# A change to a kernel

A Trainium2 kernel in raw Bass. Each change is traced through the code before it is run; then its result is given, and at the end why.

## The inputs

From the reference program:

~~~python
D_MODEL = 1024
BATCH = 1
SEQ = 1024
DEPTH = 1
DEC_BATCH = 8
DEC_SEQ = 1
PAST_LEN = 2048
PAGE_SIZE = 128
HEAD_DIM = 64
NSA_HEADS = 8
NSA_GROUPS = 2
HPG = NSA_HEADS // NSA_GROUPS
ROT_DIM = HEAD_DIM // 4
ROPE_THETA = 500000.0
CMP_BLK = 32
CMP_STRIDE = 16
CMP_HID = HEAD_DIM
SLC_BLK = 64
N_SEL = 16
WINDOW = 512
Q_BLK = 128
HG_HEADS = 4
HG_FDIM = 128
HG_IDIM = 128
HG_CHUNK = 64
D_FF = 2816
CONV_W = 3
EPS = 1e-6
NEG = -1e30
NSA_WIDTH = NSA_HEADS * HEAD_DIM
KV_WIDTH = NSA_GROUPS * HEAD_DIM
HG_FWIDTH = HG_HEADS * HG_FDIM
HG_IWIDTH = HG_HEADS * HG_IDIM
IN_SPLITS = (NSA_WIDTH, KV_WIDTH, KV_WIDTH, KV_WIDTH, KV_WIDTH, KV_WIDTH, KV_WIDTH, 3 * NSA_HEADS,
             HG_FWIDTH, HG_FWIDTH, HG_IWIDTH, HG_IWIDTH, D_MODEL, D_MODEL)
N_IN = sum(IN_SPLITS)
kernel_name = 'nsa_hgrn2_gated_hybrid_step'
~~~

The reference program's inputs, by name, type and shape:

~~~text
x_prompt: float32 [1, 1024, 1024]
x_sample: float32 [8, 1, 1024]
cache_cmp_k: float32 [1, 160, 128, 2, 64]
cache_cmp_v: float32 [1, 160, 128, 2, 64]
cache_slc_k: float32 [1, 160, 128, 2, 64]
cache_slc_v: float32 [1, 160, 128, 2, 64]
cache_win_k: float32 [1, 8, 512, 2, 64]
cache_win_v: float32 [1, 8, 512, 2, 64]
state_hgrn: float32 [1, 8, 4, 128, 128]
state_ffn_conv: float32 [1, 8, 2, 2816]
page_table: int32 [8, 16]
c_prompt: float32 [1, 1024]
c_sample: float32 [8, 1024]
ada_w: float32 [1, 1024, 6144]
ada_b: float32 [1, 6144]
norm_attn: float32 [1, 1024]
norm_ffn: float32 [1, 1024]
w_in: float32 [1, 1024, 5400]
q_gain: float32 [1, 64]
k_gain: float32 [1, 3, 64]
cmp_w1: float32 [1, 2, 2048, 64]
cmp_w2: float32 [1, 2, 64, 64]
cmp_pe: float32 [1, 2, 32, 64]
hg_lb: float32 [2, 512]
hg_norm: float32 [1, 128]
w_br_nsa: float32 [1, 512, 1024]
w_br_hg: float32 [1, 512, 1024]
w_out: float32 [1, 1024, 1024]
w_up: float32 [1, 1024, 5632]
conv_w: float32 [1, 3, 2816]
conv_b: float32 [1, 2816]
w_down: float32 [1, 2816, 1024]
~~~

## The kernel

This version passes the check below. Parts that the changes do not touch are left out, as marked.

~~~python
import math
import numpy as np
import concourse.bass as bass
import concourse.mybir as mybir
F32 = mybir.dt.float32
F32R = mybir.dt.float32r
BF16 = mybir.dt.bfloat16
I32 = mybir.dt.int32
U32 = mybir.dt.uint32
U8 = mybir.dt.uint8
ALU = mybir.AluOpType
ACT = mybir.ActivationFunctionType
AX = mybir.AxisListType
P = 128
D = 1024
KT = D // P
SEQ = 1024
NB = 8
TOK = SEQ + NB
TT = SEQ // P
CH = TOK // 3
HD = 64
NH = 8
# ... lines 24 to 40 left out
FT = DFF // P
# ... lines 42 to 52 left out
class Chain:
    def __init__(self, sem):
        self.sem, self.base, self.n, self.per = sem, 0, 0, None
    def link(self, eng, ins):
        self.n += 1
        ins.then_inc(self.sem, 1)
        eng.wait_ge(self.sem, self.base + self.n)
    def enter(self, i, per):
        self.before = self.base + self.n
        self.base, self.n, self.per = self.before + i * per, 0, per
# ... lines 63 to 68 left out
    add = np.zeros((P, 2, P), np.float32)
# ... lines 70 to 126 left out
    s.work, s.work_short = region("work", 26416)
# ... lines 128 to 130 left out
    s.add = sb("add", [P, 2, P], BF16)
# ... lines 132 to 142 left out
    s.psall = nc.alloc_psum_tensor("psall", [P, 8 * 512], F32)
    s.ps = [s.psall[:, 512 * i:512 * (i + 1)] for i in range(8)]
    s.stage_sems = []
    def sem(name):
        s.stage_sems.append(nc.alloc_semaphore(name))
        return s.stage_sems[-1]
    s.sem = sem
# ... lines 150 to 163 left out
def wait(eng, sem, value):
    if not isinstance(value, int) or value > 0:
        eng.wait_ge(sem, value)
# ... lines 167 to 170 left out
def view(t, start, *shape):
    n = 1
    for x in shape:
        n *= x
    v = t[:, start:start + n]
    if len(shape) == 1:
        return v
    names = "abcd"[:len(shape)]
    return v.rearrange(f"p ({' '.join(names)}) -> p {' '.join(names)}", **dict(zip(names, shape)))
# ... lines 180 to 185 left out
def product(pe, out, w, x, first, last):
    pe.matmul(out, w[0], x[0], start=first, stop=False)
    pe.matmul(out, w[0], x[1], start=False, stop=False)
    return pe.matmul(out, w[1], x[0], start=False, stop=last)
class Norm:
    def __init__(self, s, name, A, shift, t, lo, sq, logs, rstd, part, banks):
        self.s, self.A, self.shift, self.t, self.lo = s, A, shift, t, lo
        self.sq, self.logs, self.rstd, self.part, self.banks = sq, logs, rstd, part, banks
        self.squared, self.summed, self.rstd_ready = (s.sem(f"{name}_{x}") for x in ("squared", "summed", "rstd"))
        self.scaled, self.hi_ready, self.ready = (s.sem(f"{name}_{x}") for x in ("scaled", "hi", "ready"))
    def square(self, act, k):
        wait(act, self.summed, k - 1)
        act.activation(self.sq[k % 2], self.s.xT[:, k, :], ACT.Square).then_inc(self.squared, 1)
    def sum(self, pe, k):
        pe.wait_ge(self.squared, k + 1)
        for c in range(3):
            last = pe.matmul(self.s.ps[self.banks[c]][:, 0:CH], self.s.ones[:, :], self.sq[k % 2][:, c * CH:(c + 1) * CH],
                             start=(k == 0), stop=(k == KT - 1))
        last.then_inc(self.summed, 1)
    def root(self, act):
        s = self.s
        act.wait_ge(self.summed, KT)
        for c in range(3):
            last = act.activation(self.logs[:, c * CH:(c + 1) * CH], s.ps[self.banks[c]][:, 0:CH], ACT.Ln,
# ... lines 210 to 219 left out
    def scale_and_take_low(self, v):
        s, ch, t = self.s, self.s.dve_chain, self.t
        dec = slice(SEQ, TOK)
        part = self.part
        ch.link(v, v.tensor_tensor(part, s.xT[:, :, dec], self.A[:, :, 1:NB + 1], ALU.mult))
        ch.link(v, v.tensor_tensor(part, part, bc(self.rstd[:, dec].unsqueeze(1), (P, KT, NB)), ALU.mult))
        ch.link(v, v.tensor_tensor(t[:, :, dec], part, s.mod[:, self.shift:self.shift + KT, 1:NB + 1], ALU.add))
        ch.link(v, high(v, s.hT[:, :, dec], t[:, :, dec]))
        ch.link(v, low(v, self.lo[:, :, dec], t[:, :, dec], s.hT[:, :, dec]))
# ... lines 229 to 238 left out
def stage_modulation(nc, s, T, norm, projections):
# ... lines 240 to 257 left out
    with nc.Block() as block:
        @block.sync
        def _(sp):
# ... lines 261 to 264 left out
            for n in range(PANELS):
                wait(sp, panel_used, n - 3)
# ... lines 267 to 276 left out
        def _(act):
# ... lines 278 to 291 left out
            for g in range(1, NGRP, 2):
# ... lines 293 to 295 left out
                act.activation(s.xT[:, 4 * half:4 * half + 4, t * P:t * P + n],
                               view(s.ps[2 + g % 4], 0, 4, P)[:, :, 0:n], ACT.Copy).then_inc(evac_a, 1)
# ... lines 298 to 304 left out
        def _(pe):
# ... lines 306 to 357 left out
            pe.sem_inc(ada_done, 1)
        @block.vector
        def _(v):
# ... lines 361 to 368 left out
            def take_rows(b):
                v.wait_ge(panel_used, 2 * b + 2)
                wait(v, summed, b - 1)
# ... lines 372 to 379 left out
            v.nop().then_inc(evac_v, 1)
# ... lines 381 to 397 left out
    ch = s.dve_chain
    ch.link(v, v.tensor_scalar(A[:, :, :], s.mod[:, scale:scale + KT, :], 1.0, None, ALU.add))
    ch.link(v, v.tensor_tensor(A[:, :, :], A[:, :, :], bc(s.vec[:, gain:gain + KT].unsqueeze(2), (P, KT, 9)), ALU.mult))
class TokenMajorWeights:
    def __init__(self, s, T):
        self.groups = ((C_Q, 512), (C_KC, 384), (C_VS, 408), (C_HI, 512))
        home, short = (s.work, s.ring), (s.work_short, s.ring_short)
        self.raw = [view(home[g % 2], 4096, KT, w) for g, (_, w) in enumerate(self.groups)]
        self.hi, self.lo = ([short[g % 2](at, KT, w) for g, (_, w) in enumerate(self.groups)] for at in (0, 4096))
# ... lines 407 to 409 left out
    def load(self, eng, g):
        c, w = self.groups[g]
# ... lines 412 to 418 left out
def stage_token_major(nc, s, T, weights, norm):
    groups, raw, w_hi, w_lo, w_loaded = weights.groups, weights.raw, weights.hi, weights.lo, weights.loaded
    cut, split = weights.cut, weights.split
# ... lines 422 to 436 left out
    with nc.Block() as block:
        @block.gpsimd
        def _(pool):
            weights.take_low(pool, 1)
            for g in (2, 3):
                pool.wait_ge(mm, (g - 1) * NT)
                weights.load(pool, g)
                weights.take_low(pool, g)
        @block.sync
        def _(sp):
            weights.load(sp, 1)
# ... lines 448 to 476 left out
        def _(pe):
# ... lines 478 to 494 left out
            for u in range(UNITS):
                g, t = u // NT, u % NT
                n, w = rows_of(t), groups[g][1]
# ... lines 498 to 502 left out
                if u == 0:
                    for k in range(KT):
                        pe.wait_ge(norm.ready, k + 1)
                        for first in range(n_psum):
                            cols = slice(first * P, (first + 1) * P)
                            last = product(pe, s.ps[first][:, 0:w], (s.hT[:, k, cols], s.xT_r[:, k, cols]),
# ... lines 509 to 515 left out
                for k in range(KT):
                    last = product(pe, s.ps[u % n_psum][0:n, 0:w], (s.hT[:, k, cols], s.xT_r[:, k, cols]),
# ... lines 518 to 521 left out
        def _(act):
            ch = s.act_chain
            def evacuate(u):
# ... lines 525 to 528 left out
                if g == 0:
                    src = view(s.ps[6 + u % 2], 0, HPG, P)[:, :, 0:n]
                    act.activation(s.qT[:, :, cols], src, ACT.Copy).then_inc(turn_read, 1)
                else:
                    dst = s.ksT if g == 1 else s.kwT
                    act.activation(dst[:, cols], s.ps[6 + u % 2][:, 0:n], ACT.Copy).then_inc(turn_read, 1)
            norm.take_high(act)
            for u in range(UNITS):
# ... lines 537 to 540 left out
                if g == 3:
                    ch.link(act, act.activation(s.vhi[0:n, t, :], ps[0:n, :], ACT.Copy))
                    act.nop().then_inc(act_free, 1)
                    act.nop().then_inc(copied, 1)
# ... lines 545 to 551 left out
                elif g == 1:
                    if u >= NT + 3:
                        act.wait_ge(sent[u % 3], 16 * 3 * ((u - NT) // 3))
                    act.activation(qn[u % 3][0:n, P:2 * P], ps[0:n, P:2 * P], ACT.Copy)
                    act.activation(sq[u % 2][0:n, 0:384], ps[0:n, 0:384], ACT.Square).then_inc(squared, 1)
                else:
                    act.activation(s.vkv[0:n, t, :, :], ps[0:n, 0:512].rearrange("p (a c) -> p a c", a=2)[:, :, 0:P],
                                   ACT.Copy)
# ... lines 560 to 562 left out
                act.nop().then_inc(act_free, 1)
                act.nop().then_inc(copied, 1)
# ... lines 565 to 572 left out
        def _(v):
# ... lines 574 to 579 left out
            weights.take_high(v, 1)
            for u in range(3 * NT):
                if u in (NT + 6, 2 * NT + 6):
                    v.wait_ge(mm, (u // NT) * NT)
                    weights.take_high(v, u // NT + 1)
# ... lines 585 to 611 left out
                v.nop().then_inc(dve_free, 1)
# ... lines 613 to 627 left out
                v.nop().then_inc(normed, 1)
            for u in range(3 * NT, UNITS):
                v.nop().then_inc(dve_free, 1)
def stage_compress(nc, s, T):
# ... lines 632 to 673 left out
    with nc.Block() as block:
# ... lines 675 to 700 left out
        def _(pe):
# ... lines 702 to 711 left out
            def turn(q, a, n):
                pe.wait_ge(*((prompt_in[a], 16) if isinstance(q, int) and q == 0 else (rows_in[a], 16 * q)))
                for bank in range(4):
                    wait(pe, evac_a if bank % 2 else evac_v, 2 * (2 * q + a - 1) + bank // 2 + 1)
# ... lines 716 to 719 left out
            def mix(q, a, n):
                pe.wait_ge(evac_a, 2 * (2 * q + a) + 2)
                pe.wait_ge(evac_v, 2 * (2 * q + a) + 2)
                wait(pe, summed, 2 * q + a - 1)
# ... lines 724 to 727 left out
            def make(q, a, n):
                m = n - 1
                pe.wait_ge(gelu, 2 * q + a + 1)
                wait(pe, placed, 2 * q + a - 1)
# ... lines 732 to 740 left out
        def evacuate(eng, copy, done, banks):
            def run(q, a, n):
                wait(eng, mixed, 2 * q + a - 1)
# ... lines 744 to 753 left out
        def _(act):
            act.wait_ge(pe_terms, 1)
            def lift_gelu(q, a, n):
                m = n - 1
                act.wait_ge(mixed, 2 * q + a + 1)
                wait(act, summed, 2 * q + a - 1)
# ... lines 760 to 763 left out
                wait(act, made, 2 * q + a - 1)
                act.activation(act_h[a][0:HD, :, 0:m], hid[a][0:HD, :, 0:m], ACT.Gelu_apprx_tanh).then_inc(gelu, 1)
            act.wait_ge(pe_read, 2)
            pipeline(act, evacuate(act, lambda o, i: act.activation(o, i, ACT.Copy), evac_a, (1, 3)), lift_gelu, nothing)
        @block.vector
        def _(v):
# ... lines 770 to 778 left out
            def add(q, a, n):
                m = n - 1
                v.wait_ge(lift, 2 * q + a + 1)
                wait(v, gelu, 2 * q + a - 1)
# ... lines 783 to 807 left out
        self.last = first + self.n - 1
# ... lines 809 to 854 left out
def stage_prompt_attention(nc, s, T):
# ... lines 856 to 872 left out
    both = [view(s.psall, 1024 * i, NG, 512) for i in range(3)]
# ... lines 874 to 879 left out
    added, summed, rooted = s.sem("a_added"), s.sem("a_summed"), s.sem("a_rooted")
# ... lines 881 to 887 left out
    with nc.Block() as block:
# ... lines 889 to 903 left out
        def _(pool):
# ... lines 905 to 907 left out
            for b in branches:
                for i in range(1, b.n):
                    p = b.first + i
                    pool.wait_ge(exped, p + 1)
                    if i == 1:
                        wait(pool, summed, b.index - 1)
                    else:
                        pool.wait_ge(added, adds_of[b.index] + i - 1)
                    pool.tensor_tensor(acc[b.index % 2], prob[(p - 1) % 3] if i == 1 else acc[b.index % 2],
                                       prob[p % 3], ALU.add).then_inc(added, 1)
            pool.wait_ge(window_out, 32)
        @block.tensor
        def _(pe):
# ... lines 921 to 991 left out
            def values(b, i):
                p = b.first + i
                pe.wait_ge(exped, p + 1)
                if i == 0:
                    wait(pe, combined, b.index - 1)
# ... lines 997 to 1002 left out
            def close(b):
# ... lines 1004 to 1006 left out
                wait(pe, added, adds_of[b.index] + b.n - 1)
# ... lines 1008 to 1024 left out
        def _(act):
            ch = s.act_chain
            def cut_queries(b):
                if b.rank >= 2:
                    act.wait_ge(scored, branches[3 * (b.rank - 2) + 2].last + 1)
                act.activation(q_hi[b.rank % 2], s.qT[:, :, b.t * P:(b.t + 1) * P], ACT.Copy).then_inc(q_cut, 1)
            def exponents(b, i):
# ... lines 1032 to 1034 left out
                if p >= 3:
# ... lines 1036 to 1039 left out
                    else:
                        act.wait_ge(added, adds_of[w.index] + max(1, k))
                act.activation(prob[p % 3][0:n], both[slot_of["pair", b.index, i] % 3][0:n],
                               ACT.Exp).then_inc(exped, 1)
            def invert(b):
                ps = both[slot_of["close", b.index, 0] % 3]
                wait(act, combined, b.index)
                act.wait_ge(gated, b.index + 1)
                act.activation(gate, ps[:, 1, :], ACT.Copy)
# ... lines 1049 to 1054 left out
            for i in range(3):
                act.activation(k_hi[i], k_raw[i], ACT.Copy).then_inc(k_cut, 1)
# ... lines 1057 to 1067 left out
        def _(v):
# ... lines 1069 to 1083 left out
            def list_rows(b):
                m, r = most[b.index % 2], rows[b.index % 2]
                raw = s.gates[:, b.t, :].rearrange("p (g j c) -> p g j c", g=NG, c=3)[:, :, :, b.kind]
                wait(v, turned, b.index - 1)
# ... lines 1088 to 1142 left out
def stage_decode_attention(nc, s, T):
    ROWS = NB * NH
# ... lines 1145 to 1174 left out
    S = s.psall[:, 4 * 512:6 * 512]
# ... lines 1176 to 1186 left out
    with nc.Block() as block:
# ... lines 1188 to 1215 left out
        def _(pe):
# ... lines 1217 to 1311 left out
            weights = lambda tiles, n, i, b: tiles[:, n * P + i * ROWS + b * NH:n * P + i * ROWS + b * NH + 32]
            for b in range(NB):
# ... lines 1314 to 1322 left out
                for k in (3, 0, 1, 2):
                    pe.matmul(O[quad(k), b, :], weights(win_prT, k % 2, k // 2, b), win_vals[b][:, k, :],
                              start=first and k == 3, stop=False, skip_group_check=True)
            for b in range(NB):
                pe.wait_ge(buf_in[b % BUFS], 16 * (b // BUFS + 3))
                for y in range(2):
                    for i in range(2):
                        for k in range(4):
                            last = pe.matmul(O[quad(k), b, :], weights(prT, 4 * y + k, i, b),
# ... lines 1332 to 1349 left out
        def _(act):
            ch = s.act_chain
            exps = [0]
            def exp_rows(weights, bias, total, new):
                exps[0] += 1
                act.wait_ge(v_to_a, exps[0])
                ch.link(act, act.activation(weights, weights, ACT.Exp, bias=bias, accum_out=total))
                if new is not None:
                    ch.link(act, act.activation(new, new, ACT.Exp, bias=bias))
                act.nop().then_inc(a_to_v, 1)
            copy = lambda o, i: act.activation(o, i, ACT.Copy)
# ... lines 1361 to 1369 left out
        def _(v):
# ... lines 1371 to 1383 left out
            def compressed_rows():
# ... lines 1385 to 1387 left out
                v.nop().then_inc(v_to_a, 1)
# ... lines 1389 to 1395 left out
                v.nop().then_inc(v_to_pe, 1)
            def compressed_weights():
# ... lines 1398 to 1406 left out
                v.nop().then_inc(v_to_pe, 1)
# ... lines 1408 to 1417 left out
            def exponents():
# ... lines 1419 to 1421 left out
                v.nop().then_inc(v_to_a, 1)
                act_done()
                v.nop().then_inc(v_to_pe, 1)
            def scale(weights, kind):
# ... lines 1426 to 1431 left out
                v.tensor_scalar(weights, weights, st[:, 8:9], None, ALU.mult)
                ch.link(v, v.tensor_tensor(new, new, st[:, 8:9], ALU.mult))
                ch.link(v, v.tensor_scalar(new_d, own, new, None, ALU.mult))
                v.nop().then_inc(v_to_pe, 1)
            def window_weights():
# ... lines 1437 to 1439 left out
                v.nop().then_inc(v_to_pe, 1)
# ... lines 1441 to 1464 left out
            v.nop().then_inc(q_ready, 1)
# ... lines 1466 to 1488 left out
            v.nop().then_inc(v_to_pe, 1)
# ... lines 1490 to 1497 left out
def stage_hgrn(nc, s, T, next_weights):
# ... lines 1499 to 1506 left out
    S = view(s.ring, 7168, TT, P)
# ... lines 1508 to 1515 left out
    od, sqd, lnd, rstd_d, part = (st[:, 64 + 8 * i:72 + 8 * i] for i in range(5))
# ... lines 1517 to 1533 left out
    with nc.Block() as block:
        @block.sync
        def _(sp):
            sp.dma_start(kdT.bitcast(I32), T["c_levels"]).then_inc(masks_in, 16)
            for h in range(HGH):
                for i, c in enumerate(kinds):
                    j = 3 * h + i
                    wait(sp, projected, 3 * (j - 1))
# ... lines 1542 to 1545 left out
        def _(pool):
            def load_states(h):
                wait(pool, states_out, 32 * h)
                wait(pool, dec_out, h)
# ... lines 1550 to 1572 left out
        def _(pe):
            def project(r, u, part):
# ... lines 1575 to 1577 left out
                if part == 0:
                    if c == 0:
                        pe.wait_ge(split, j + 1)
                    wait(pe, evac, n - 2)
                cols = slice(c * CH, (c + 1) * CH)
                for i in range(4 * part, 4 * part + 4):
                    last = product(pe, s.ps[c][:, 0:CH], (w_hi[j % 2][:, i, :], w_lo[j % 2][:, i, :]),
                                   (s.hT[:, i, cols], s.xT_r[:, i, cols]), i == 0, i == KT - 1)
                if part == 1:
                    last.then_inc(projected, 1)
            def take_level(h, n):
                p = h % 2
                for half in range(2):
                    wait(pe, picked, 2 * (8 * h + n - 1) + half + 1)
# ... lines 1592 to 1602 left out
            def attend(h, u):
                p = h % 2
                if u == 4:
                    pe.wait_ge(widened, 14 * (h + 1))
                    wait(pe, o_read, h)
# ... lines 1608 to 1655 left out
        def _(act):
            ch = s.act_chain
            func = (ACT.Copy, ACT.Sigmoid, ACT.Silu)
            def evacuate(r, u):
# ... lines 1660 to 1662 left out
                if u == 6:
                    wait(act, o_read, r - 1)
                act.activation(dst[:, c * CH:(c + 1) * CH], s.ps[c][:, 0:CH], func[kind]).then_inc(evac, 1)
            def attend(h, u):
                if u == 4:
                    act.wait_ge(kd_turned, h + 1)
                    act.activation(kdT.rearrange("p c n -> p (c n)"), s.psall[:, 6 * 512:8 * 512],
                                   ACT.Copy).then_inc(kd_copied, 1)
# ... lines 1671 to 1690 left out
        def _(v):
# ... lines 1692 to 1704 left out
            def cut_weights(j):
                v.wait_ge(w_loaded[j % 2], 16 * (j // 2 + 1))
                wait(v, projected, 3 * (j - 1))
# ... lines 1708 to 1715 left out
            def widen(h, m, half):
# ... lines 1717 to 1724 left out
                v.nop().then_inc(widened, 1)
# ... lines 1726 to 1732 left out
            def attend(h, u):
                p = h % 2
                if u == 0:
                    wait(v, o_ready, h)
# ... lines 1737 to 1757 left out
                if u == 5:
                    v.wait_ge(updates, h + 1)
                    wait(v, states_out, 32 * h)
                    src = view(s.psall, 6 * 512, TT, P)
                    dec = factors(P)
                    ch.link(v, v.tensor_copy(S[:, 0, :], src[:, 0, :]))
                    for c in range(1, TT):
                        ch.link(v, v.scalar_tensor_tensor(out=S[:, c, :], in0=S[:, c - 1, :], scalar=dec[:, c:c + 1],
                                                          in1=src[:, c, :], op0=ALU.mult, op1=ALU.add))
                    v.nop().then_inc(states, 1)
# ... lines 1768 to 1771 left out
                if u == 8:
# ... lines 1773 to 1775 left out
                    ch.link(v, v.scalar_tensor_tensor(out=part, in0=od, scalar=s.vec[:, 72:73], in1=rstd_d,
                                                      op0=ALU.mult, op1=ALU.mult))
                    v.tensor_tensor(s.oH[:, h, SEQ:TOK], part, sg[p][:, SEQ:TOK], ALU.mult)
# ... lines 1779 to 1803 left out
def stage_mix(nc, s, T, gate_weights):
# ... lines 1805 to 1812 left out
    part = view(s.work, 23696, TOK)
# ... lines 1814 to 1819 left out
    with nc.Block() as block:
# ... lines 1821 to 1852 left out
        def _(pe):
# ... lines 1854 to 1865 left out
            pe.sem_inc(folded, 1)
            with pe.Fori(0, KT // 2) as i:
                for h in range(2):
                    n = 2 * i + h
                    pe.wait_ge(split, n + 1)
                    for kind in range(4):
                        branch = kind // 2
                        for c in range(3):
                            cols = slice(c * CH, (c + 1) * CH)
                            out = s.ps[3 * (kind % 2) + c][:, 0:CH]
                            pe.wait_ge(free_v if kind % 2 else free_a, 6 * n + 3 * branch + c + 1)
                            if kind % 2 == 0:
                                for k in range(KT):
                                    last = product(pe, out, (w_hi[h][:, branch, k, :], w_lo[h][:, branch, k, :]),
# ... lines 1880 to 1890 left out
            pe.sem_inc(ada_done, 1)
        @block.scalar
        def _(act):
            act.sem_inc(free_a, 3)
            with act.Fori(0, KT // 2) as i:
                for h in range(2):
                    n = 2 * i + h
                    for branch in range(2):
                        act.wait_ge(free_v, 6 * n + (3 if branch else 1))
                        for c in range(3):
                            act.wait_ge(product_done, 12 * n + 6 * branch + c + 1)
                            act.activation(sig[branch][:, c * CH:(c + 1) * CH], s.ps[c][:, 0:CH],
# ... lines 1903 to 1905 left out
                    act.activation(by_row, s.ps[6], ACT.Copy).then_inc(rows_out, 1)
        @block.vector
        def _(v):
            ch = s.dve_chain
            v.sem_inc(free_v, 3)
# ... lines 1911 to 1913 left out
            def body(n, h, i, more):
                for branch in range(2):
                    for c in range(3):
                        v.wait_ge(free_a, 6 * n + 3 * branch + c + 4)
                        v.wait_ge(product_done, 12 * n + 6 * branch + c + 4)
                        cols = slice(c * CH, (c + 1) * CH)
                        at = mix[:, bass.ds(n * TOK + c * CH, CH)]
                        ch.link(v, v.tensor_tensor(part[:, cols] if branch else at, sig[branch][:, cols],
                                                   s.ps[3 + c][:, 0:CH], ALU.mult))
                        v.nop().then_inc(free_v, 1)
                        if branch:
                            v.tensor_tensor(at, at, part[:, cols], ALU.add)
                if more:
                    cut_weights(h, i + 2)
            cut_weights(0, 1)
            cut_weights(1, 1)
            with v.Fori(0, KT // 2 - 1) as i:
                ch.enter(i, 12)
                for h in range(2):
                    body(2 * i + h, h, i, True)
            ch.leave(KT // 2 - 1)
            for h in range(2):
                body(KT - 2 + h, h, 0, False)
# ... lines 1937 to 1939 left out
def stage_out_projection(nc, s, T, norm):
# ... lines 1941 to 1944 left out
    part = view(s.ring, 4096, NB)
    loaded = [s.sem(f"w_loaded{i}") for i in range(2)]
    x_in, cut, split = s.sem("w_x_in"), s.sem("w_cut"), s.sem("w_split")
    mix_ready, mix_cut, made, added = s.sem("w_mix_ready"), s.sem("w_mix_cut"), s.sem("w_made"), s.sem("w_added")
    mix_ready_p = s.sem("w_mix_ready_p")
    BANKS = 5
    with nc.Block() as block:
# ... lines 1952 to 1969 left out
        def _(pe):
            for n in range(KT):
                pe.wait_ge(split, n + 1)
                if n == 0:
                    for k in range(KT):
# ... lines 1975 to 1978 left out
                        for c in range(3):
                            cols = slice(c * CH, (c + 1) * CH)
                            last = product(pe, s.ps[c][:, 0:CH], (w_hi[0][:, k, :], w_lo[0][:, k, :]),
# ... lines 1982 to 1984 left out
                for c in range(3 if n else 0):
                    cols = slice(c * CH, (c + 1) * CH)
                    wait(pe, added, 3 * n + c - BANKS + 1)
                    for k in range(KT):
                        last = product(pe, s.ps[(3 * n + c) % BANKS][:, 0:CH], (w_hi[n % 2][:, k, :], w_lo[n % 2][:, k, :]),
                                       (mix_hi[:, k, cols], mix_lo[:, k, cols]), k == 0, k == KT - 1)
                    last.then_inc(made, 1)
                if n >= 1:
                    norm.sum(pe, n - 1)
            norm.sum(pe, KT - 1)
        @block.scalar
        def _(act):
            for k in range(KT):
                act.activation(mix_hi[:, k, :], mix[:, k, :], ACT.Copy).then_inc(mix_cut, 1)
            for n in range(KT):
                act.wait_ge(added, 3 * n + 3)
                norm.square(act, n)
            norm.root(act)
        @block.vector
        def _(v):
            ch = s.dve_chain
            def cut_weights(n):
                v.wait_ge(loaded[n % 2], 16 * (n // 2 + 1))
                high(v, w_hi[n % 2], raw[n % 2]).then_inc(cut, 1)
            cut_weights(0)
            cut_weights(1)
            for k in range(KT):
                if k % 3 != 2:
                    v.wait_ge(mix_cut, k + 1)
                    low(v, mix_lo[:, k, :], mix[:, k, :], mix_hi[:, k, :]).then_inc(mix_ready, 1)
            v.wait_ge(x_in, 16)
            for n in range(KT):
                for c in range(3):
                    ps = s.ps[(3 * n + c) % BANKS]
                    v.wait_ge(made, 3 * n + c + 1)
                    m = CH if c < 2 else CH - NB
                    at = s.xT[:, n, c * CH:c * CH + m]
                    last = v.scalar_tensor_tensor(out=at, in0=ps[:, 0:m], scalar=s.mod[:, G1 + n, 0:1], in1=at,
                                                  op0=ALU.mult, op1=ALU.add)
                    if c < 2:
                        last.then_inc(added, 1)
                ch.link(v, v.tensor_tensor(part, ps[:, m:CH], s.mod[:, G1 + n, 1:NB + 1], ALU.mult))
                ch.link(v, v.tensor_tensor(s.xT[:, n, SEQ:TOK], s.xT[:, n, SEQ:TOK], part, ALU.add))
                v.nop().then_inc(added, 1)
                if n + 2 < KT:
                    cut_weights(n + 2)
class UpWeights:
    def __init__(self, s, T):
        self.raw = [view(s.ring, 4096 * f + 2048, 2, KT, P) for f in range(2)]
        self.split = [[s.ring_short(4096 * f + 2048 * i, 2, KT, P) for i in range(2)] for f in range(2)]
        self.rows = view(s.work, 19208, DFF)
        self.loaded, self.rows_in = [s.sem(f"f_up_in{i}") for i in range(2)], s.sem("f_rows_in")
        self.w_up = T["w_up"].rearrange("(k p) n -> p k n", p=P)
        self.state = T["state_ffn_conv"]
    def load(self, sp, f, h):
        for part in range(2):
            sp.dma_start(self.raw[h][:, part], self.w_up[:, :, bass.ds(part * DFF + f * P, P)]).then_inc(self.loaded[h], 16)
    def load_ahead(self, sp):
        sp.dma_start(self.rows[0:2 * NB, :], self.state[0].rearrange("b j f -> (b j) f")).then_inc(self.rows_in, 16)
        self.load(sp, 0, 0)
        self.load(sp, 1, 1)
def stage_ffn(nc, s, T, up_weights, norm):
    GR = FT // 2
    w_dn = T["w_down"].rearrange("(g e p) n -> p (g e) n", e=2, p=P)
    hi, lo = s.hT, s.work_short(0, KT, TOK)
    a = [view(s.work, 12384 + 2064 * i, 2, TOK) for i in range(2)]
    aH, aL = ([s.work_short(at + 2064 * i, 2, TOK) for i in range(2)] for at in (8256, 12384))
    u = view(s.work, 16512, SEQ + 2)
# ... lines 2053 to 2059 stand in the diff
    raw_last, wd_last = view(s.ring, 2048, 2, D), [s.ring_short(2048 * i, 2, D) for i in range(2)]
    raw_u, wu, up_in, load_up = up_weights.raw, up_weights.split, up_weights.loaded, up_weights.load
    dn_in, up_cut, dn_cut = s.sem("f_dn_in"), s.sem("f_up_cut"), s.sem("f_dn_cut")
    last_in = s.sem("f_last_in")
    up_split, dn_split, a_ready = s.sem("f_up_split"), s.sem("f_dn_split"), s.sem("f_a_ready")
# ... lines 2065 to 2070 stand in the diff
        body(0, 0, True, False)
        with eng.Fori(0, GR // 2) as i:
            if ch:
                ch.enter(i, per)
            body(2 * i + 1, 1, True, True)
            body(2 * i + 2, 0, True, True)
        if ch:
            ch.leave(GR // 2)
        body(GR, 1, False, True)
    with nc.Block() as block:
        @block.sync
        def _(sp):
            def load_down(g):
                sp.wait_ge(d_made, 24 * g + 1)
                sp.dma_start(raw_d, w_dn[:, bass.ds(2 * g, 2), :]).then_inc(dn_in, 16)
            up_weights.load_ahead(sp)
            sp.wait_ge(copied, 1)
            with sp.Fori(0, GR - 1) as g:
                for h in range(2):
                    f = 2 * g + 2 + h
                    sp.wait_ge(v_made, 3 * (f - 1))
                    load_up(sp, f, h)
                load_down(g)
            sp.wait_ge(v_made, 3 * (FT - 1))
            sp.dma_start(raw_last, w_dn[:, 2 * GR - 2:2 * GR, :]).then_inc(last_in, 16)
            sp.wait_ge(copied, 1 + (FT + 3) // 4)
            sp.dma_start(T["p_cf"][0, 0], rows[0:2, :]).then_inc(out, 16)
            sp.dma_start(T["s_cf"][0, :, 1], rows[2:2 + NB, :]).then_inc(out, 16)
            sp.wait_ge(out, 32)
        @block.gpsimd
        def _(pool):
            pool.dma_start(T["s_cf"][0, :, 0], T["state_ffn_conv"][0, :, 1]).then_inc(buf_out, 16)
            def low_up(f, h):
                pool.wait_ge(up_cut, f + 1)
                low(pool, wu[h][1], raw_u[h], wu[h][0]).then_inc(up_split, 1)
            def body(g, par, up, down):
                if up:
                    low_up(2 * g + 1, 1)
                if down:
                    pool.wait_ge(dn_cut, g)
                    low(pool, wd[1], raw_d, wd[0]).then_inc(dn_split, 1)
                if up:
                    if up != "last":
                        low_up(2 * g + 2, 0)
                    else:
                        pool.wait_ge(dn_cut, GR)
                        low(pool, wd_last[1], raw_last, wd_last[0]).then_inc(dn_split, 1)
            low_up(0, 0)
            body(0, 0, True, False)
            with pool.Fori(0, GR // 2 - 1) as i:
                body(2 * i + 1, 1, True, True)
                body(2 * i + 2, 0, True, True)
            body(GR - 2, 1, True, True)
            body(GR - 1, 0, "last", True)
            pool.wait_ge(buf_out, 16)
        @block.tensor
        def _(pe):
            pe.sem_inc(d_made, 1)
            pe.wait_ge(up_weights.rows_in, 16)
            for f in range(FT):
                last = pe.transpose(s.ps[6][:, f * 16:(f + 1) * 16], rows[0:2 * NB, f * P:(f + 1) * P],
                                    s.ident[0:2 * NB, 0:2 * NB])
            last.then_inc(turned, 1)
            pe.wait_ge(copied, 1)
            def body(g, par, up, down):
                for h in range(2 if up else 0):
                    f = 2 * g + h
                    pe.wait_ge(up_split, f + 1)
                    if isinstance(f, int) and f == 0:
                        pe.wait_ge(u_read, 1)
                        pe.wait_ge(v_read, 1)
                        for k in range(KT):
                            pe.wait_ge(norm.ready, k + 1)
                            for part, made in enumerate((u_made, v_made)):
                                for c in range(3):
                                    cols = slice(c * CH, (c + 1) * CH)
                                    last = product(pe, s.ps[3 * part + c][:, 0:CH], [w[:, part, k, :] for w in wu[h]],
                                                   (hi[:, k, cols], lo[:, k, cols]), k == 0, k == KT - 1)
                                    if k == KT - 1:
                                        last.then_inc(made, 1)
                        continue
                    for part, (read, made) in enumerate(((u_read, u_made), (v_read, v_made))):
                        pe.wait_ge(read, 3 * f + 1)
                        for c in range(3):
                            cols = slice(c * CH, (c + 1) * CH)
                            for k in range(KT):
                                last = product(pe, s.ps[3 * part + c][:, 0:CH], [w[:, part, k, :] for w in wu[h]],
                                               (hi[:, k, cols], lo[:, k, cols]), k == 0, k == KT - 1)
                            last.then_inc(made, 1)
                if down:
                    weights = wd if up else wd_last
                    pe.wait_ge(dn_split, g)
                    pe.wait_ge(a_ready, 2 * g)
                    for n in range(KT):
# ... lines 2165 to 2175 stand in the diff
                    pe.wait_ge(copied, f // 4)
                last = pe.transpose(s.ps[6 + f // 4 % 2][0:NB + 2, (f % 4) * P:(f % 4 + 1) * P],
                                    tails[:, f * 10:(f + 1) * 10], s.ident[:, :])
                if f % 4 == 3 or f == FT - 1:
                    last.then_inc(turned, 1)
        @block.scalar
        def _(act):
            ch = s.act_chain
            act.sem_inc(u_read, 1)
            norm.take_high(act)
            act.wait_ge(copied, 1)
            def body(g, par, up, down):
                for h in range(2 if up else 0):
                    f = 2 * g + h
                    act.wait_ge(conv_v, f + 1)
                    for c in range(3):
                        m = CH if c < 2 else CH - NB
                        act.wait_ge(u_made, 3 * f + c + 1)
                        last = act.activation(u[:, 2 + c * CH:2 + c * CH + m], s.ps[c][:, 0:m], ACT.Copy)
                        if c < 2:
                            last.then_inc(u_read, 1)
                    ch.link(act, last)
                    act.activation(tails[:, bass.ds(10 * f, 2)], s.ps[2][:, m - 2:m], ACT.Copy)
                    ch.link(act, act.activation(tails[:, bass.ds(10 * f + 2, NB)], s.ps[2][:, m:CH], ACT.Copy))
                    act.nop().then_inc(u_read, 1)
                    tap, bias = conv[:, bass.ds(2 * FT + f, 1)], conv[:, bass.ds(3 * FT + f, 1)]
                    act.wait_ge(v_read, 3 * f + 1)
                    act.activation(y[:, 0:SEQ], u[:, 2:SEQ + 2], ACT.Identity, scale=tap, bias=bias)
                    act.activation(y[:, SEQ:TOK], tails[:, bass.ds(10 * f + 2, NB)], ACT.Identity, scale=tap,
# ... lines 2205 to 2210 stand in the diff
            ch = s.dve_chain
            ch.link(v, v.memset(u[:, 0:2], 0.0))
            v.memset(dec, 0.0)
            def cut_up(f, h, times):
                v.wait_ge(up_in[h], 32 * times)
                if not (isinstance(f, int) and f < 2):
                    v.wait_ge(v_made, 3 * (f - 1))
                high(v, wu[h][0], raw_u[h]).then_inc(up_cut, 1)
            v.wait_ge(turned, 1)
            v.tensor_copy(bufT.rearrange("p (f j b) -> p f j b", j=2, b=NB),
                          view(s.ps[6], 0, FT, NB, 2).rearrange("p f b j -> p f j b")).then_inc(copied, 1)
            v.wait_ge(copied, 1)
# ... lines 2223 to 2228 stand in the diff
                v.wait_ge(conv_a, f + 1)
                taps = [conv[:, bass.ds(j * FT + f, 1)] for j in range(2)]
                ch.link(v, v.scalar_tensor_tensor(out=y[:, 0:SEQ], in0=u[:, 1:SEQ + 1], scalar=taps[1],
                                                  in1=y[:, 0:SEQ], op0=ALU.mult, op1=ALU.add))
                v.scalar_tensor_tensor(out=y[:, 0:SEQ], in0=u[:, 0:SEQ], scalar=taps[0], in1=y[:, 0:SEQ],
                                       op0=ALU.mult, op1=ALU.add)
                yd = y[:, SEQ:TOK]
                ch.link(v, v.scalar_tensor_tensor(out=yd, in0=bufT[:, bass.ds(16 * f + NB, NB)], scalar=taps[1],
                                                  in1=yd, op0=ALU.mult, op1=ALU.add))
                v.scalar_tensor_tensor(out=yd, in0=bufT[:, bass.ds(16 * f, NB)], scalar=taps[0], in1=yd,
                                       op0=ALU.mult, op1=ALU.add).then_inc(conv_v, 1)
            def hidden(f, h, par):
                whole, hi, lo = (t[par][:, h, :] for t in (a, aH, aL))
                v.wait_ge(silu_done, f + 1)
                for c in range(3):
                    cols = slice(c * CH, (c + 1) * CH)
                    v.wait_ge(v_made, 3 * f + c + 1)
                    last = v.tensor_tensor(whole[:, cols], y[:, cols], s.ps[3 + c][:, 0:CH], ALU.mult)
                    if c < 2:
                        last.then_inc(v_read, 1)
                ch.link(v, last)
                v.nop().then_inc(v_read, 1)
                ch.link(v, high(v, hi, whole))
                low(v, lo, whole, hi).then_inc(a_ready, 1)
            def body(g, par, up, down, more=True):
                if up:
                    cut_up(2 * g + 1, 1, g + 1)
                if down and up:
                    v.wait_ge(dn_in, 16 * g)
                    v.wait_ge(d_made, 24 * (g - 1) + 1)
                    high(v, wd[0], raw_d).then_inc(dn_cut, 1)
                if up:
                    convolve(2 * g)
                    hidden(2 * g, 0, par)
                    if more:
                        cut_up(2 * g + 2, 0, g + 2)
                    else:
                        v.wait_ge(last_in, 16)
                        v.wait_ge(v_made, 3 * (FT - 1))
                        high(v, wd_last[0], raw_last).then_inc(dn_cut, 1)
                    convolve(2 * g + 1)
                if down:
                    for n in range(KT):
                        for c in range(3):
# ... lines 2273 to 2288 stand in the diff
            body(GR - 2, 1, True, True)
            body(GR - 1, 0, True, True, more=False)
            body(GR, 1, False, True)
            v.wait_ge(added, 24 * GR + 2)
            ch.link(v, v.tensor_tensor(dec, dec, s.mod[:, G2:G2 + KT, 1:NB + 1], ALU.mult))
            ch.link(v, v.tensor_tensor(x[:, :, SEQ:TOK], x[:, :, SEQ:TOK], dec, ALU.add))
            for g in range((FT + 3) // 4):
                n = min(4, FT - 4 * g) * P
                v.wait_ge(turned, g + 2)
                v.tensor_copy(rows[0:NB + 2, 512 * g:512 * g + n], s.ps[6 + g % 2][0:NB + 2, 0:n]).then_inc(copied, 1)
def stage_output(nc, s, T):
    y = [view(s.ring, 1024 * i, D) for i in range(2)]
    turned, done = s.sem("o_turned"), [s.sem("o_done_v"), s.sem("o_done_a")]
    sent = [s.sem(f"o_sent{i}") for i in range(2)]
    with nc.Block() as block:
        @block.tensor
        def _(pe):
            for t in range(TT + 1):
                n = rows_of(t)
                for half in range(2):
                    g = 2 * t + half
                    wait(pe, done[half], t - 3)
                    for j in range(4):
                        last = pe.transpose(s.ps[g % 8][0:n, j * P:(j + 1) * P],
                                            s.xT[:, 4 * half + j, t * P:t * P + n], s.ident[:, :])
                    last.then_inc(turned, 1)
        def copy_half(eng, copy, half):
            for t in range(TT + 1):
                n = rows_of(t)
                eng.wait_ge(turned, 2 * t + half + 1)
                wait(eng, sent[t % 2], 16 * (t // 2))
                copy(y[t % 2][0:n, 512 * half:512 * (half + 1)], s.ps[(2 * t + half) % 8][0:n, :]).then_inc(done[half], 1)
        @block.vector
        def _(v):
            copy_half(v, v.tensor_copy, 0)
        @block.scalar
        def _(act):
            copy_half(act, lambda o, i: act.activation(o, i, ACT.Copy), 1)
        @block.sync
        def _(sp):
            for t in range(TT + 1):
                for half in range(2):
                    sp.wait_ge(done[half], t + 1)
                dst = T["y_prompt"][0, t * P:(t + 1) * P] if t < TT else T["y_sample"][:, 0]
                sp.dma_start(dst, y[t % 2][0:rows_of(t), :]).then_inc(sent[t % 2], 16)
            for b in range(2):
                sp.wait_ge(sent[b], 16 * len(range(b, TT + 1, 2)))
def program(nc, T):
    s = allocate(nc)
    projections = TokenMajorWeights(s, T)
    norm = Norm(s, "n1", s.A1, SH1, s.xT, s.xT_r, [view(s.work, 10760 + 1032 * i, TOK) for i in range(2)],
                view(s.work, 12824, TOK), view(s.work, 13856, TOK), view(s.work, 14888, KT, NB), (1, 6, 7))
    stage_modulation(nc, s, T, norm, projections)
    stage_token_major(nc, s, T, projections, norm)
    stage_compress(nc, s, T)
    stage_prompt_attention(nc, s, T)
    recycle(nc, s)
    stage_decode_attention(nc, s, T)
    gate_weights = GateWeights(s, T)
    stage_hgrn(nc, s, T, gate_weights)
    stage_mix(nc, s, T, gate_weights)
    norm = Norm(s, "n2", s.A2, SH2, view(s.work, 0, KT, TOK), s.work_short(0, KT, TOK),
                [view(s.ring, 4104 + 1032 * i, TOK) for i in range(2)], view(s.ring, 6168, TOK),
                view(s.work, 24768, TOK), view(s.work, 25800, KT, NB), (5, 6, 7))
# ... lines 2353 to 2388 left out
~~~

## The check

Each version is built for the chip and then run in the instruction-level simulator with its race detector on. The run must end, and the outputs must be finite and agree with the reference within bounds. A version can fail by a data race, a semaphore race, a deadlock, NaN or inf, wrong values, a read of memory that it has not written, or a refusal by the build. The simulator fills memory that was never written with NaN and refuses most reads of bytes that still belong to an earlier tile.

## Change 1, to the kernel above

~~~diff
--- before.py
+++ after.py
@@ -2053,7 +2053,7 @@
     y = view(s.work, 17540, TOK)
     tails = view(s.work, 18572, FT * (NB + 2))
     bufT = view(s.work, 18792, FT * 2 * NB)
-    dec = view(s.work, 19144, KT, NB)
+    dec, dec_part = view(s.work, 19144, KT, NB), view(s.work, 25864, KT, NB)
     rows = up_weights.rows
     raw_d = view(s.work, 19208 + 2048, 2, D)
     wd = [s.work_short(19208 + 2048 * i, 2, D) for i in range(2)]
@@ -2065,6 +2065,7 @@
     u_made, v_made, d_made, added = s.sem("f_u_made"), s.sem("f_v_made"), s.sem("f_d_made"), s.sem("f_added")
     buf_out, turned, copied, out = s.sem("f_buf_out"), s.sem("f_turned"), s.sem("f_copied"), s.sem("f_out")
     u_read, v_read, silu_done, conv_a, conv_v = (s.sem(f"f_{n}") for n in ("u_read", "v_read", "silu", "conv_a", "conv_v"))
+    dec_copied, dec_added = s.sem("f_dec_copied"), s.sem("f_dec_added")
     conv = s.conv[:, :, :].rearrange("p j f -> p (j f)")
     x = s.xT
     def groups(eng, body, per=None, ch=None):
@@ -2165,11 +2166,16 @@
                         for c in range(3):
                             cols = slice(c * CH, (c + 1) * CH)
                             pe.wait_ge(added, 24 * (g - 1) + 3 * n + c + 1)
+                            if c == 1:
+                                wait(pe, dec_copied, KT * (g - 1) + n)
                             for e in range(2):
                                 last = product(pe, s.ps[6 + (3 * n + c) % 2][:, 0:CH], [w[:, e, n * P:(n + 1) * P] for w in weights],
                                                (aH[1 - par][:, e, cols], aL[1 - par][:, e, cols]), e == 0, e == 1)
                             last.then_inc(d_made, 1)
-            groups(pe, body)
+            body(0, 0, True, False)
+            for g in range(1, GR):
+                body(g, g % 2, True, True)
+            body(GR, 1, False, True)
             pe.wait_ge(added, 24 * GR + 2)
             for f in range(FT):
                 if f % 4 == 0 and f >= 8:
@@ -2205,6 +2211,11 @@
                                    bias=bias).then_inc(conv_a, 1)
                     act.wait_ge(conv_v, f + 2)
                     act.activation(y, y, ACT.Silu).then_inc(silu_done, 1)
+                if down:
+                    act.wait_ge(dec_added, g)
+                    for n in range(KT):
+                        act.wait_ge(d_made, 24 * (g - 1) + 3 * n + 4)
+                        act.activation(dec_part[:, n, :], s.ps[6 + n % 2][:, CH - NB:CH], ACT.Copy).then_inc(dec_copied, 1)
             groups(act, body, 8, ch)
         @block.vector
         def _(v):
@@ -2223,6 +2234,7 @@
             v.sem_inc(v_read, 1)
             v.sem_inc(conv_v, 1)
             v.sem_inc(added, 2)
+            v.sem_inc(dec_added, 1)
             cut_up(0, 0, 1)
             norm.scale_and_take_low(v)
             def convolve(f):
@@ -2273,16 +2285,18 @@
                             m = CH if c < 2 else CH - NB
                             ps = s.ps[6 + (3 * n + c) % 2]
                             v.wait_ge(d_made, 24 * (g - 1) + 3 * n + c + 2)
-                            if c == 2:
-                                ch.link(v, v.tensor_tensor(dec[:, n, :], dec[:, n, :], ps[:, m:CH], ALU.add))
                             at = x[:, n, c * CH:c * CH + m]
                             v.scalar_tensor_tensor(out=at, in0=ps[:, 0:m], scalar=s.mod[:, G2 + n, 0:1], in1=at,
                                                    op0=ALU.mult, op1=ALU.add).then_inc(added, 1)
                 if up:
                     hidden(2 * g + 1, 1, par)
+                if down:
+                    v.wait_ge(dec_copied, KT * g)
+                    ch.link(v, v.tensor_tensor(dec, dec, dec_part, ALU.add))
+                    v.nop().then_inc(dec_added, 1)
             body(0, 0, True, False)
             with v.Fori(0, GR // 2 - 1) as i:
-                ch.enter(i, 2 * (8 + KT))
+                ch.enter(i, 2 * (8 + 1))
                 body(2 * i + 1, 1, True, True)
                 body(2 * i + 2, 0, True, True)
             ch.leave(GR // 2 - 1)
~~~

### Trace

1. The hunks, in order.
- `dec_part` is a new view of `s.work` at 25864, [P, KT, NB], 64 fp32 words.
- Two new semaphores: `dec_copied` and `dec_added`.
- PE down loop: at `c == 1` a new `wait(pe, dec_copied, KT * (g - 1) + n)`. Banks 6 and 7.
- PE: `groups(pe, body)` becomes a Python loop over g = 1..GR-1, with body(0) before and body(GR) after.
- ACT: when `down`, it waits on `dec_added` and copies `s.ps[6 + n % 2][:, CH - NB:CH]` to `dec_part[:, n, :]` for eight n, each incrementing `dec_copied`.
- DVE: `v.sem_inc(dec_added, 1)` up front. The per-n add from PSUM to `dec` goes. One add of `dec_part` comes at the body's end, after `dec_copied`. `ch.enter` takes 18 instead of 32.

2. Space. `region("work", 26416)`; `dec_part` covers 25864..25927, which fits. The n2 norm's `part` is 25800..25863 and `rstd` is 24768..25799. `raw_d` is 21256..23303 and `rows` 19208..22023. None of these reaches 25864. Every column of `dec_part` read by DVE is written by ACT's eight copies first, under `v.wait_ge(dec_copied, KT * g)`. No unwritten read.

3. Right bank and columns? TOK = 1032, CH = 344, so the decode columns are 336:344 of the c = 2 product. Its bank is 6 + (3n+2)%2 = 6 + n%2, as ACT uses. PE starts `d_made` at 1; product number j = 24(g-1)+3n+c brings it to j+2. For c = 2 that is 24(g-1)+3n+4, exactly ACT's wait. The value copied is the finished one. ACT reads PSUM and writes SBUF in fp32, which is legal.

4. Bank reuse inside the down loop. Product j waits `added >= j+1`; `added` starts at 2, so j-1 DVE reads are complete, covering products 0..j-2. The prior user of j's bank is j-2. Only when that was a c = 2 product does ACT also hold the bank, so j is a c = 1 product of the next n.
- g=1, n=0, c=1: no earlier decode copy; `wait` skips value 0.
- g=1, n=1, c=1 (j=4, bank 6): the prior user is n=0, c=2. The wait is `dec_copied >= 1`, copy 0 done.
- g=5, n=0, c=1: bank 7, prior user g=4, n=7, c=2. The wait is 8·4 = 32, every copy of groups 1 to 4.
- g=11, n=7, c=1 (bank 6): the wait is 87, so copy n=6 of the last group is done.
Every write inside this loop is ordered after ACT's read.

5. What follows the loop? The last c = 2 product is g=11, n=7 in bank 7. ACT's copy of it would bring `dec_copied` to 88. PE next has `pe.wait_ge(added, 24 * GR + 2)` = 266, then `pe.transpose(s.ps[6 + f // 4 % 2][0:NB + 2, (f % 4) * P:(f % 4 + 1) * P], ...)`. For f = 4..7 this is bank 7. f = 6 writes columns 256:384 on partitions 0..9, and ACT's pending read is columns 336:344 on all partitions. The bytes overlap.

6. Does some line order that copy before those transposes? `added` is incremented only by DVE's `scalar_tensor_tensor`, 264 of them plus 2. The last one depends on `d_made`, not on ACT. DVE's `v.wait_ge(dec_copied, KT * g)` for g = 11 stands after those increments, so 266 may be reached with `dec_copied` still 87. The transposes' own guard is `if f % 4 == 0 and f >= 8: pe.wait_ge(copied, ...)`, which excludes f = 4..7. For f = 8 on, `copied` comes from DVE after its dec wait, so those are ordered. The gap is f = 4..7 only. Before the change, the decode read was a DVE instruction, linked before the last `added`; the removed add carried that order away.

7. Does ACT usually finish first? ACT and DVE wake on the same `d_made` value. DVE's c = 2 instruction spans 336 columns and ACT's copy 8, and PE does four transposes to bank 6 before bank 7. In time the copy probably lands earlier, but no semaphore states it. A detector following semaphore order reports the pair on any timing.

8. ACT and DVE on one bank. For c = 2, DVE's `ps[:, 0:m]` and ACT's 336:344 both open at `d_made >= 24(g-1)+3n+4`, same bank, all quadrants. The Trainium skill's PSUM page states that two engines on one bank and quadrant collide even for two reads at disjoint columns. Nothing orders these two in any group. Whether the simulator flags two reads cannot be told from printed lines; if it does, this also lands in data race and comes first, at g=1, n=0.

9. `dec_part` reuse. ACT at group g waits `dec_added >= g`; the start is 1, and DVE adds one after its linked add of group g-1. ACT's overwrite is thus ordered after DVE's read.

10. Could a cycle arise? ACT reaches group g's copies after `silu` of 2g+1, which needs `convolve(2g+1)`; DVE does that before its down loop. PE's up products need `v_read` from `hidden(2g)`, also earlier. PE then needs `dec_copied`, ACT needs `d_made`, DVE needs both, all increasing. DVE's `hidden(2g+1)` comes before its `dec_copied` wait and needs only `silu_done` and `v_made`. No deadlock.

11. Chain count. Per DVE body: two `convolve` at 2 links, two `hidden` at 2 links, and 1 new add, giving 9; two bodies give 18 = `2 * (8 + 1)`. ACT gains no link, so 8 per iteration stands. The unrolled PE loop has parity `g % 2` with GR = 11, and body(11, 1) matches the others.

12. Weighing. Arithmetic, space, link counts and in-loop bank reuse hold. The final group's ACT read of bank 7 is unordered with PE's transposes at f = 4..7, on overlapping bytes, and the shared-bank reads stand beside it. The forecast is a reported data race; values would likely have been right otherwise.

Verdict before the run: it fails with a data race (chance of passing: 6 in 100).

### Result

The version failed with a data race.

~~~text
PsumBankConflict: PSUM bank conflict (core 0): Activation READ(psall) and the earlier DVE READ(psall) both use PSUM bank 6, partitions 0-31, and nothing orders them: the earlier instruction is DVE instruction #1428 and engine Activation is only synchronized with DVE instructions through #1426.
Prior Instruction I-17844 : DVE TensorScalarPtr wait:S[f_d_made]>=R[DVE_tmp_17841] out=[dt.float32@xT_set+688:[[8256, 128], [1, 336]]] in=[dt.float32@psall_set+3072:[[4096, 128], [1, 336]], dt.float32@mod_set+360:[[432, 128], [1, 1]], dt.float32@xT_set+688:[[8256, 128], [1, 336]]] op0=AluOpType.mult reverse0=False op1=AluOpType.add reverse1=False apply_transpose=False is_tensor_scalar_addr=False is_scalar_tensor_tensor=True is_tensor_tensor_scan=False negate_second_output=False  update:S[f_added]++1
Current Instruction I-17403 : ACT Activation wait:S[f_d_made]>=R[Activation_tmp_17400] out=[dt.float32@work_set+25864:[[26416, 128], [1, 8]]] in=[dt.float32@psall_set+3408:[[4096, 128], [1, 8]], 0, 1, 0] func=ActivationFunctionType.Copy  update:S[f_dec_copied]++1
~~~

## Trying a fix

Step 8: the DVE read at `psall` 3072 and the ACT read at 3408 share bank 6, both opened by `f_d_made`. ACT must wait for that DVE read's `added`. Steps 5 and 6's gap also needs closing: PE must await all 88 copies before its transposes.

~~~diff
--- before.py
+++ after.py
@@ -2178,4 +2178,5 @@
             body(GR, 1, False, True)
             pe.wait_ge(added, 24 * GR + 2)
+            pe.wait_ge(dec_copied, KT * GR)
             for f in range(FT):
                 if f % 4 == 0 and f >= 8:
@@ -2215,5 +2216,5 @@
                     act.wait_ge(dec_added, g)
                     for n in range(KT):
-                        act.wait_ge(d_made, 24 * (g - 1) + 3 * n + 4)
+                        act.wait_ge(added, 24 * (g - 1) + 3 * n + 5)
                         act.activation(dec_part[:, n, :], s.ps[6 + n % 2][:, CH - NB:CH], ACT.Copy).then_inc(dec_copied, 1)
             groups(act, body, 8, ch)
~~~

`added` starts at 2, so 24(g-1)+3n+5 counts DVE's read for c = 2, which itself waited for the product. PE's `c == 1` wait keeps later users of the bank behind ACT, and 88 copies now precede the transposes. The last ACT wait is 266, the total reached. DVE needs no copy until its down loop is over, so no cycle arises. The risk left is a fault in lines not printed, such as another user of `dec_part`'s words. Chance of passing: 88 in 100.

The patched version passed the check.

The run confirms that the patched version passes; it was not run on a chip. The patch cures the fault: ACT's copy now follows DVE's read of the same bank, so the two reads no longer overlap. The try's "DVE needs no copy until its down loop is over" is false: PE's `c == 1` products wait for copies, and DVE waits for those products. There is still no cycle, because the copy of n, once past the group's `dec_added` wait, waits only for DVE's read of the c = 2 product of n, which stands before the products of n + 1. The wait for 88 could stand before f = 4: the transposes before it write bank 6, whose last copy is the 87th, and PE has already waited for that one.

## Why change 1 failed

Two engines' reads of one PSUM bank and quadrant need an order, even at disjoint columns. Before the change, DVE made both reads, in program order.

A chip would be harmed if the reads overlap, which the shared wait makes likely. The Trainium skill's PSUM page reports ScalarE and VectorE reads at disjoint columns raising `PSUM_COLLISION`, mostly with wrong data. This kernel was not run on a chip.

The trace in hindsight. Step 8 decided it, naming this pair "at g=1, n=0", though it left open whether two reads are flagged. The message's offsets 688 and 25864 show n = 0; it prints no group. The message settles that they are. Step 12 led instead with the last group's race, which is not what the message reports.

Recounted and holding: the waits of 32 and 87 in step 4, 266 and columns 256:384 in step 5, 9 links per body and 18 in step 11.

The second fault, steps 5 and 6, holds by the code, but no run shows it. The patched version closes it with PE's wait for `KT * GR`, a hunk that no run tested alone. Step 7's timing was a guess, not run.

To carry over. When part of a PSUM result is moved from one engine to another, check that the two engines' reads of that bank and quadrant are ordered, even when both only read and their columns are disjoint; one shared producer semaphore releases both together.
